# A change to a kernel

A Trainium2 kernel in Tile for eight cores. Each change is traced through the code before it is run; then its result is given, and at the end why.

## The inputs

From the reference program:

~~~python
D_MODEL = 1024
BATCH = 1
SEQ = 512
DEPTH = 2
HEAD_DIM = 64
MIX_WIDTH = D_MODEL
FOURIER_WIDTH = MIX_WIDTH // 2
N_HEADS = (MIX_WIDTH - FOURIER_WIDTH) // HEAD_DIM
N_KV_HEADS = 2
KV_GROUP = N_HEADS // N_KV_HEADS
WINDOW = 128
BLOCK = 128
ROPE_THETA = 10000.0
D_FF = 2816
CONV_WIDTH = 3
EPS = 1e-6
Q_COLS = N_HEADS * HEAD_DIM
KV_COLS = N_KV_HEADS * HEAD_DIM
IN_COLS = FOURIER_WIDTH + Q_COLS + 2 * KV_COLS
kernel_name = "hybrid_fourier_swa_convffn_encoder"
_drawn_inputs = setup_float32
def setup_float32(seed: int = 0) -> dict:
    key = jax.random.key(0)
    ks = jax.random.split(key, 16)
    f32 = jnp.float32
    res_scale = (2.0 * DEPTH) ** -0.5
    def nrm(k, shape, scale):
        return jax.random.normal(k, shape, f32) * scale
    return {
        "x": nrm(ks[0], (BATCH, SEQ, D_MODEL), 1.0),
        "norm1": 1.0 + nrm(ks[1], (DEPTH, D_MODEL), 0.02),
        "w_in": nrm(ks[2], (DEPTH, D_MODEL, IN_COLS), D_MODEL ** -0.5),
        "w_fourier": nrm(ks[3], (DEPTH, FOURIER_WIDTH, FOURIER_WIDTH), FOURIER_WIDTH ** -0.5),
        "b_fourier": nrm(ks[4], (DEPTH, FOURIER_WIDTH), 0.02),
        "q_norm": 1.0 + nrm(ks[5], (DEPTH, HEAD_DIM), 0.02),
        "k_norm": 1.0 + nrm(ks[6], (DEPTH, HEAD_DIM), 0.02),
        "sink": nrm(ks[7], (DEPTH, N_HEADS), 0.5),
        "g_fourier_out": 1.0 + nrm(ks[8], (DEPTH, FOURIER_WIDTH), 0.02),
        "g_attn_out": 1.0 + nrm(ks[9], (DEPTH, Q_COLS), 0.02),
        "w_o": nrm(ks[10], (DEPTH, MIX_WIDTH, D_MODEL), MIX_WIDTH ** -0.5 * res_scale),
        "norm2": 1.0 + nrm(ks[11], (DEPTH, D_MODEL), 0.02),
        "w_up": nrm(ks[12], (DEPTH, D_MODEL, 2 * D_FF), D_MODEL ** -0.5),
        "conv_w": nrm(ks[13], (DEPTH, CONV_WIDTH, 2 * D_FF), CONV_WIDTH ** -0.5),
        "conv_b": nrm(ks[14], (DEPTH, 2 * D_FF), 0.02),
        "w_down": nrm(ks[15], (DEPTH, D_FF, D_MODEL), D_FF ** -0.5 * res_scale),
    }
def setup_float32(seed=0):
    import zlib
    import numpy as np
    out = dict(_drawn_inputs(seed))
    spreads = {}
    factors = {'norm1': 3.169,
     'b_fourier': 3.3,
     'q_norm': 6.724,
     'k_norm': 7.362,
     'sink': 8.0,
     'g_fourier_out': 6.714,
     'g_attn_out': 5.834,
     'norm2': 5.515,
     'conv_b': 5.217}
    for name, (base, spread) in spreads.items():
        noise = np.random.default_rng([zlib.crc32(name.encode()), seed]).standard_normal(out[name].shape)
        drawn = base * np.exp(spread * noise) if base else spread * noise
        out[name] = __import__('jax').numpy.asarray(drawn.astype(out[name].dtype))
    for name, factor in factors.items():
        out[name] = (out[name] * factor).astype(out[name].dtype)
    return out
def setup_inputs():
    return {k: jnp.asarray(v).astype(jnp.bfloat16) for k, v in setup_float32(0).items()}
~~~

## The kernel

This version passes the check below.

~~~python
import numpy as np
import ml_dtypes
import concourse.bass as bass
from concourse import mybir
from concourse.libnrt import PhysicalAddress
from concourse.replica_groups import get_dma_mask_from_physical, logical_to_physical_core_id
BF = mybir.dt.bfloat16
HF = mybir.dt.float16
F32 = mybir.dt.float32
I32 = mybir.dt.int32
ACTF = mybir.ActivationFunctionType
ALU = mybir.AluOpType
ALL = ("core_a", "core_b", "hbm")
GROUPS = [list(range(8))]
NEG = -60000.0
CQ = 2.0 ** -20 / 1e-6
HS = (slice(0, 64), slice(64, 128))
def input_shard_spec():
    return {"w_down": (None, ALL, None), "x": (None, ALL, None)}
def _tok(r, f):
    return 64 * r + f
def _consts():
    bf = ml_dtypes.bfloat16
    n = 512
    own = np.array([[_tok(r, f) for f in range(64)] for r in range(8)])
    gtok = np.array([[[_tok(r, 4 * p + g) for g in range(4)] for p in range(16)] for r in range(8)]).reshape(128, 4)
    idx = np.arange(n)
    ang = 2.0 * np.pi * ((idx[:, None] * idx[None, :]) % n) / n
    C = np.cos(ang) / np.sqrt(n)
    S = np.sin(ang) / np.sqrt(n)
    dft = np.stack([C, -S], 0)[:, 0:128].reshape(2, 128, 128, 4).transpose(1, 3, 0, 2).copy()
    dft[:, 1] *= -1.0
    seq = np.zeros((8, 128, 4, 2, 64), np.float32)
    for r in range(8):
        seq[r, :, :, 0, :] = C[gtok][:, :, own[r]]
        seq[r, :, :, 1, :] = S[gtok][:, :, own[r]]
    d = 64
    inv = 1.0 / (10000.0 ** (np.arange(0, d, 2, dtype=np.float32) / d))
    a = own[:, None, :].astype(np.float32) * inv[None, :, None]
    cos = np.cos(a)
    sin = np.sin(a)
    cos64 = np.concatenate([cos, cos], 1)
    sin64 = np.concatenate([-sin, sin], 1)
    rope = np.stack([np.concatenate([cos64, cos64], 1), np.concatenate([sin64, sin64], 1)], 2)
    natural = own.reshape(-1)
    maskT = np.where(np.abs(own[:, :, None] - natural[None, None, :]) <= 128, 0.0, NEG)
    seld = np.zeros((128, 112), np.float32)
    for p in range(128):
        seld[p, 48 + p % 16] = 1.0
    return {
        "seld": seld.astype(bf),
        "dft": dft.reshape(128, -1).astype(np.float16),
        "seq": seq.reshape(8 * 128, 512).astype(np.float16),
        "rope": rope.reshape(8 * 128, 128).astype(np.float32),
        "maskT": maskT.reshape(8 * 64, 512).astype(np.float16),
    }
def kernel(tc, ins, outs):
    nc = tc.nc
    K = {k: nc.inline_tensor(v, name="cst_" + k) for k, v in _consts().items()}
    out = outs[0]
    from contextlib import ExitStack
    with ExitStack() as st:
        cp = st.enter_context(tc.sbuf_pool(name="const", bufs=1))
        wp = st.enter_context(tc.sbuf_pool(name="wts", bufs=1))
        ap = st.enter_context(tc.sbuf_pool(name="act", bufs=1))
        tp = st.enter_context(tc.sbuf_pool(name="tmp", bufs=1))
        tq = st.enter_context(tc.sbuf_pool(name="tmp2", bufs=2))
        pools = {t: st.enter_context(tc.psum_pool(name="ps" + t, bufs=n)) for t, n in (("a", 2), ("t", 4), ("b", 1), ("s", 1))}
        def ct(shape, dt, name):
            return cp.tile(shape, dt, name=name)
        dma = nc.sync.dma_start
        eye = ct([128, 128], BF, "eye")
        nc.gpsimd.memset(eye[:], 1.0)
        nc.gpsimd.affine_select(out=eye[:], in_=eye[:], compare_op=ALU.is_equal, fill=0.0, base=0,
                                pattern=[[-1, 128]], channel_multiplier=1)
        eye = eye[:]
        mats = ct([128, 4, 128], BF, "mats")
        perm, blk64, dupm, swpm = [mats[:, i, :] for i in range(4)]
        ev = eye.rearrange("p (a b c) -> p a b c", a=2, b=2)
        pv4 = perm.rearrange("p (a b c) -> p a b c", a=2, b=2)
        for b_ in range(2):
            nc.gpsimd.tensor_copy(pv4[:, :, b_], ev[:, :, 1 - b_])
        nc.gpsimd.tensor_copy(dupm.rearrange("p (a b) -> p a b", a=2), eye[:, 0:64].unsqueeze(1).to_broadcast([128, 2, 64]))
        nc.gpsimd.tensor_copy(swpm.rearrange("p (a b) -> p a b", a=2), perm[:, 0:64].unsqueeze(1).to_broadcast([128, 2, 64]))
        nc.vector.memset(blk64, 0.0)
        for o in (slice(0, 64), slice(64, 128)):
            nc.vector.memset(blk64[o, o], 1.0 / 64)
        selw = ct([128, 136], HF, "selw")
        nc.vector.memset(selw[:], 0.0)
        for i2 in range(2):
            nc.vector.memset(selw[64 * i2:64 * i2 + 64, 8 + i2:9 + i2], 1.0 / 64)
        bck = ct([128, 4, 128], HF, "bck")
        nc.vector.memset(bck[:], 0.0)
        cmat = ct([128, 5, 128], BF, "cmat")
        one1k, one512, c30, epsm, epsq = [cmat[:, i, :] for i in range(5)]
        hi = float(ml_dtypes.bfloat16(1e-6))
        for ap_, v in ((one1k, 1.0 / 1024), (epsm, 0.0), (epsm[0:1], hi), (epsm[32:33], 1e-6 - hi),
                       (one512, 1.0 / 512), (c30, 2.0 ** -30), (epsq, 0.0), (epsq[0:1], hi * 2.0 ** -20),
                       (epsq[32:33], (1e-6 - hi) * 2.0 ** -20)):
            nc.vector.memset(ap_, v)
        prowq = ct([4, 64], BF, "prowq")
        prow1 = ct([16, 128], BF, "prow1")
        nc.scalar.dma_start(out=prow1[:], in_=ins["norm1"][:, :].rearrange("l (k p) -> (l k) p", p=128))
        xr = ct([64, 1024], BF, "xr")
        dma(out=xr[:], in_=ins["x"][0])
        prow2 = ct([16, 128], BF, "prow2")
        upad = [ct([128, 514], HF, f"upad{i}") for i in range(2)]
        for u_ in upad:
            nc.vector.memset(u_[:], 0.0)
        prow = ct([128, 128], BF, "prow")
        nc.gpsimd.memset(prow[:], 0.0)
        W = [{}, {}]
        for l in range(2):
            W[l]["up"] = wp.tile([128, 8, 2, 352], BF, name=f"wup{l}")
            W[l]["dn"] = wp.tile([128, 3, 1024], BF, name=f"wdn{l}")
        def load_in(l, parts, us=(0, 4)):
            wi = ins["w_in"][l].rearrange("(k p) c -> p k c", p=128)
            res = []
            for nm in parts:
                lo, n = {"kv": (1024, 256), "u": (0, 512), "q": (512, 512)}[nm]
                if nm not in W[l]:
                    W[l][nm] = wp.tile([128, 8, n], BF, name="w" + nm)
                d = 8 if nm == "kv" else 4
                for c in (0,) if nm == "kv" else us:
                    res.append(dma(out=W[l][nm][:, c:c + d, :], in_=wi[:, c:c + d, lo:lo + n]))
            return res
        bfp = [ct([128, 512], BF, f"bfp{l}") for l in range(2)]
        for l in range(2):
            nc.gpsimd.memset(bfp[l][:], 0.0)
        def load_f(l):
            W[l]["f"] = wp.tile([128, 4, 512], BF, name="wf")
            return [dma(out=W[l]["f"][:, m:m + 2], in_=ins["w_fourier"][l].rearrange("(p m) c -> p m c", m=4)[:, m:m + 2])
                    for m in (0, 2)] + [dma(out=bfp[l][0:1, :], in_=ins["b_fourier"][l:l + 1, :])]
        def load_oa(l, hhs=(0, 1)):
            if "oa" not in W[l]:
                W[l]["oa"] = wp.tile([128, 4, 1024], BF, name="woa")
            return [dma(out=W[l]["oa"][64 * hh:64 * hh + 64],
                        in_=ins["w_o"][l, 512 + 256 * hh:768 + 256 * hh, :].rearrange("(i d) c -> d i c", d=64))
                    for hh in hhs]
        def load_of(l, es=(0, 1)):
            if "of" not in W[l]:
                W[l]["of"] = wp.tile([128, 4, 1024], BF, name="wof")
            return [dma(out=W[l]["of"][:, :, 512 * e:512 * e + 512],
                        in_=ins["w_o"][l, 0:512, 512 * e:512 * e + 512].rearrange("(k p) c -> p k c", p=128)) for e in es]
        def load_up(l, gvs=(0, 1), ks_=((0, 8),)):
            wu_ = ins["w_up"][l].rearrange("(k p) f -> p k f", p=128)
            return [dma(out=W[l]["up"][:, k0:k1, gv, :], in_=wu_[:, k0:k1, bass.ds(pid * 352 + 2816 * gv, 352)])
                    for gv in gvs for k0, k1 in ks_]
        def load_dn(l):
            wd_ = ins["w_down"][l]
            return [dma(out=W[l]["dn"][:, 0:2, :], in_=wd_[0:256, :].rearrange("(j p) c -> p j c", p=128)),
                    dma(out=W[l]["dn"][0:96, 2, :], in_=wd_[256:352, :])]
        load_in(0, ["kv"])
        load_in(0, ["q"], (0,))
        dma(out=prowq[0:2, :], in_=ins["q_norm"][:, :])
        dma(out=prowq[2:4, :], in_=ins["k_norm"][:, :])
        sinkb = ct([128, 16], BF, "sinkb")
        sk = ins["sink"].tensor if hasattr(ins["sink"], "tensor") else ins["sink"]
        dma(out=sinkb[:], in_=bass.AP(tensor=sk, offset=0, ap=[[0, 128], [1, 16]]))
        pid = nc.sync.partition_id()
        rope = ct([128, 2, 64], F32, "rope")
        dma(out=rope[:].rearrange("p a b -> p (a b)"), in_=K["rope"][bass.ds(pid * 128, 128), :])
        load_in(0, ["q"], (4,))
        seq = ct([128, 2, 576], HF, "seq")
        kkt = ct([128, 2, 2, 512], HF, "kkt")
        kk = [[kkt[:, l, hh, :] for hh in range(2)] for l in range(2)]
        qq = ct([128, 2, 4, 64], HF, "qq")
        def load_mask(l):
            return [dma(out=kkt[o, l, hh, :], in_=K["maskT"][bass.ds(pid * 64, 64), :])
                    for hh, o in ((0, slice(64, 128)), (1, slice(0, 64)))]
        load_in(0, ["u"])
        load_mask(0)
        dft = ct([128, 4, 2, 128], HF, "dft")
        crow = ct([8, 2, 352], BF, "crow")
        def load_dft():
            r = [dma(out=seq[:, 0, 0:512], in_=K["seq"][bass.ds(pid * 128, 128), :])]
            r += [dma(out=dft[:].rearrange("p a b c -> p (a b c)"), in_=K["dft"][:, :])]
            return r + load_f(0)
        seld = ct([128, 112], BF, "seld")
        eyef = ct([128, 128], F32, "eyef")
        def load_rows():
            d_ = dma
            d_(out=prow[32:40, :], in_=ins["g_fourier_out"][:, :].rearrange("l (k p) -> (l k) p", p=128))
            for hh in range(2):
                d_(out=prow[40:48, 64 * hh:64 * hh + 64],
                   in_=ins["g_attn_out"][:, 256 * hh:256 * hh + 256].rearrange("l (i d) -> l i d", d=64))
            d_(out=prow2[:], in_=ins["norm2"][:, :].rearrange("l (k p) -> (l k) p", p=128))
        def load_rest():
            r = []
            r.append(dma(out=crow[0:6], in_=ins["conv_w"][:, :, :].rearrange("l t (g c) -> (l t) g c", g=2)[:, :, bass.ds(pid * 352, 352)]))
            r.append(dma(out=crow[6:8], in_=ins["conv_b"][:, :].rearrange("l (g c) -> l g c", g=2)[:, :, bass.ds(pid * 352, 352)]))
            return r + load_oa(0) + load_of(0) + load_up(0, (0,))
        ones64 = ct([128, 64], BF, "ones64")
        nc.vector.memset(ones64[:], 1.0)
        dum = ct([128, 4], F32, "dum")
        selb_eye = ct([128, 128], HF, "eyh")
        def psum(shape, dt=F32, tag="a"):
            return pools[tag].tile(shape, dt, name="p" + tag, tag=tag)
        def warm(n, tag="t"):
            pw = psum([128, 512], F32, tag)
            for _ in range(n):
                nc.tensor.matmul(pw[:], eye, mats[:, 0:4, :], start=True, stop=True)
        def gate(d, on=None):
            tc.add_manual_dep(d.ins, (on or cc.last_trigger).ins.name,
                              mybir.DependencyInfo(mybir.DependencyClass.Sync, mybir.DependencyReason.DATA),
                              reason="bulk load after the send")
        def chain(ops):
            for a_, b_ in zip(ops, ops[1:]):
                tc.add_manual_dep(b_.ins, a_.ins.name, mybir.DependencyInfo(
                    mybir.DependencyClass.NoSync, mybir.DependencyReason.SCHED_ONLY), reason="order")
        st.enter_context(tc.manual_schedule(engines={mybir.EngineType.PE, mybir.EngineType.Activation, mybir.EngineType.Pool}))
        nc.scalar.activation(dum[:, 2:3], ones64[:, 0:1], ACTF.Abs_reciprocal_sqrt)
        xT = ap.tile([128, 8, 64], F32, name="xT0")
        xps = []
        for e in (1, 0):
            pt = psum([128, 4, 64], BF)
            for k in range(4):
                nc.tensor.transpose(pt[:, k, :], xr[:, 512 * e + 128 * k:512 * e + 128 * k + 128], eye[0:64, 0:64])
            xps.insert(0, pt)
        for e in range(2):
            nc.vector.tensor_copy(xT[:, 4 * e:4 * e + 4], xps[e][:])
        pn_ = psum([128, 16], BF, "s")
        nc.tensor.transpose(pn_[:], prow1[:], eye[0:16, 0:16])
        par1 = ct([128, 16], F32, "par1")
        nc.vector.tensor_copy(par1[:], pn_[:])
        warm(2)
        nc.gpsimd.tensor_copy(bck[0:8].rearrange("p j (h c) -> p (j h) c", h=2),
                              eye[0:8, 0:8].unsqueeze(2).to_broadcast([8, 8, 64]))
        sinkf = ct([128, 8], F32, "sinkf")
        nsink = ct([128, 8], F32, "nsink")
        par = ct([128, 128], F32, "par")
        cpar = ct([128, 6, 8], F32, "cpar")
        ctab = ct([128, 2, 2, 2, 64], F32, "ctab")
        def params_qk(mid):
            parq = ct([64, 4], BF, "parq")
            pp_ = psum([64, 4], BF, "t")
            nc.tensor.transpose(pp_[:], prowq[:], eye[0:4, 0:4])
            nc.vector.tensor_copy(parq[:], pp_[:])
            mid()
            pq_ = psum([128, 2, 4], F32, "t")
            for a_ in range(2):
                nc.tensor.matmul(pq_[:, a_, :], (dupm, swpm)[a_][0:64, :], parq[:], start=True, stop=True)
            gq = ct([128, 2, 4], F32, "gq")
            nc.vector.tensor_copy(gq[:], pq_[:])
            for l in range(2):
                for qi in (1, 0):
                    for cs in range(2):
                        nc.gpsimd.tensor_scalar(ctab[:, l, qi, cs, :], rope[:, cs, :],
                                                gq[:, cs, 2 * qi + l:2 * qi + l + 1],
                                                (0.125 if qi == 0 else 1.0) * (CQ ** 0.5 if l else 1.0), ALU.mult, ALU.mult)
        def params_sink():
            for i2 in range(2):
                hs = slice(64 * i2, 64 * i2 + 64)
                src = sinkb[hs].rearrange("p (c i) -> p i c", i=2)[:, i2]
                nc.gpsimd.tensor_copy(sinkf[hs], src)
                nc.gpsimd.tensor_scalar(nsink[hs], src, -1.0, None, ALU.mult)
        def params_rest():
            pp_ = psum([128, 128], BF, "t")
            nc.tensor.transpose(pp_[:], prow[:], eye)
            nc.vector.tensor_copy(par[:], pp_[:])
        par2 = ct([128, 16], F32, "par2")
        def params_norm2():
            pp_ = psum([128, 16], BF, "t")
            nc.tensor.transpose(pp_[:], prow2[:], eye[0:16, 0:16])
            nc.vector.tensor_copy(par2[:], pp_[:])
        def params_conv():
            pc_ = psum([128, 6, 8], BF, "t")
            for gv in range(2):
                for j in range(3):
                    sz = 128 if j < 2 else 96
                    nc.tensor.transpose(pc_[0:sz, 3 * gv + j, :], crow[:, gv, 128 * j:128 * j + sz], eye[0:8, 0:8])
            cv_, pv_ = [t_[:].rearrange("p (g j) c -> p g j c", g=2) for t_ in (cpar, pc_)]
            nc.scalar.copy(cv_[:, :, 0:2], pv_[:, :, 0:2])
            nc.scalar.copy(cv_[0:96, :, 2], pv_[0:96, :, 2])
        def newton(pss, out_dt, name):
            v = tp.tile([128, 64], F32, name="nv_" + name)
            y = tp.tile([128, 64], F32, name="ny_" + name)
            z = tp.tile([128, 64], out_dt, name="nz_" + name)
            t = tp.tile([128, 64], F32, name="nt_" + name)
            V = nc.vector
            V.tensor_scalar(y[:].bitcast(I32), pss.bitcast(I32), -0.5, 1597463007.0, ALU.mult, ALU.add)
            for it in range(2):
                V.tensor_tensor(t[:], y[:], y[:], ALU.mult)
                V.scalar_tensor_tensor(t[:], t[:], -0.5, pss, ALU.mult, ALU.mult)
                V.scalar_tensor_tensor((z if it else y)[:], t[:], 1.5, y[:], ALU.add, ALU.mult)
            return z
        def root(pss, out_dt, name):
            z = tp.tile([128, 64], out_dt, name="rz_" + name)
            nc.scalar.activation(z[:], pss, ACTF.Abs_reciprocal_sqrt)
            return z
        def norm(src, nk, ones, g, hname, rs_fn=root, nwarm=0, after=None, each=None, parts=None, pre=None, mid=None, psq=None, first=None, nsum=1):
            sq = tp.tile([128, nk, 64], BF, name="sq" + str(nk))
            xg = tp.tile([128, nk, 64], F32, name="xg" + str(nk))
            pss = psum([128, 2, 64], F32, "s")
            nc.tensor.matmul(pss[:, 0:nsum], epsm, ones64[:].unsqueeze(1).to_broadcast([128, nsum, 64]), start=True, stop=False)
            pre2 = pss[:, 1]
            pss = pss[:, 0]
            parts = parts or ([(0, 4)] if nk == 4 else [(0, 4), (4, 8)])
            for k0, k1 in parts:
                sl, hk = slice(k0, k1), k1 - k0
                nc.scalar.activation(sq[:, sl], psq[:] if psq and k0 else src[:, sl], ACTF.Square)
                xo_ = (nc.gpsimd if nk == 8 and not (psq and k0 == 0) else nc.vector).tensor_tensor(
                    xg[:, sl], src[:, sl], g[:, sl].unsqueeze(2).to_broadcast([128, hk, 64]), ALU.mult)
                if first:
                    chain([first, xo_])
                for k in range(k0, k1):
                    nc.tensor.matmul(pss, ones, sq[:, k, :], start=False, stop=(nsum == 1 and k1 == parts[-1][1] and k == k1 - 1))
            if pre:
                pre()
                pre(pre2)
            if mid:
                mid()
            if nwarm:
                warm(nwarm)
            rs = rs_fn(pss, F32, "n")
            if after:
                after()
            h = ap.tile([128, nk, 64], HF, name=hname)
            hk = nk // 2
            for e in range(2):
                sl = slice(hk * e, hk * e + hk)
                nc.vector.tensor_tensor(h[:, sl], xg[:, sl], rs[:].unsqueeze(1).to_broadcast([128, hk, 64]), ALU.mult)
                if each:
                    each(e, h[:, sl])
            return h
        def dummy(f, col):
            nc.scalar.activation(dum[:, col:col + 1], ones64[:, 0:1], f)
        uvs = [ap.tile([128, 321], BF, name=f"uvs{l}") for l in range(2)]
        uvg = [ap.tile([128, 2, 4, 328], BF, name=f"uvg{l}") for l in range(2)]
        ks = [ap.tile([128, 64], HF, name=f"ks{l}") for l in range(2)]
        hg = [ap.tile([128, 4096], BF, name=f"hg{l}") for l in range(2)]
        def hgp(l, k0, n):
            return hg[l][:, 512 * k0:512 * k0 + 512 * n].rearrange("p (r k f) -> p r k f", r=8, k=n)
        rsg = [ap.tile([128, 8, 64], F32, name=f"rsg{l}") for l in range(2)]
        dp = [ap.tile([128, 2048], BF, name=f"dp{e}") for e in range(2)]
        dg = [ap.tile([128, 2, 2048], BF, name=f"dg{l}") for l in range(2)]
        og = [dg[0][0:64].rearrange("p e c -> p (e c)"), hg[0][0:64]]
        oq = [o[:, 2048 * i:2048 * i + 2048].rearrange("p (r c) -> p r c", r=8) for o in og for i in range(2)]
        shared = [t for l in range(2) for t in (uvg[l][:], kk[l][0][0:64], kk[l][1][64:128], hg[l][:], rsg[l][:], dg[l][:])]
        cc = st.enter_context(tc.collective(replica_groups=GROUPS, shared_outs=shared, sems=25))
        semi = iter(cc.sems)
        def bcast(dst, src, prev=None, hold=False, **kw):
            s, inc, dsts = prev or (next(semi), 0, [])
            inc += cc.remote_dma_broadcast_einops(dst, src, remote_sem=s, **kw)
            dsts = dsts + [dst]
            if not hold:
                cc.wait_inc(s, inc, acquire=dsts)
            return s, inc, dsts
        def split(src):
            xs = [tp.tile([128, 8, 64], BF, name=f"uc{i}") for i in range(2)]
            nc.gpsimd.tensor_copy(xs[0][:], src[:])
            nc.gpsimd.tensor_tensor(xs[1][:], src[:], xs[0][:], ALU.subtract)
            return xs
        for l in range(2):
            w = W[l]
            nc.gpsimd.memset(uvs[l][:, 64:65], 1.0)
            if l == 0:
                h = norm(xT[:], 8, one1k, par1[:, 0:8], "h1", nwarm=2, parts=[(4, 8), (0, 4)], psq=xps[1])
            else:
                h = ap.tile([128, 8, 64], BF, name="h1b")
                sq1 = tp.tile([128, 8, 64], BF, name="sq8")
                dv = []
                for px, sl in pxs:
                    dv.append(nc.vector.tensor_tensor(h[:, sl], px[:], par1[:, 8 + sl.start:8 + sl.stop].unsqueeze(2)
                                            .to_broadcast(list(px[:].shape)), ALU.mult))
                    nc.scalar.activation(sq1[:, sl], px[:], ACTF.Square)
                rsc = tp.tile([128, 1], F32, name="rsc")
                def rms1():
                    psc = psum([128, 1], F32, "s")
                    for hs in HS:
                        nc.tensor.matmul(psc[hs], ones64[:], epsm[:, 0:1], start=True, stop=False)
                    for k in range(8):
                        for hs in HS:
                            nc.tensor.matmul(psc[hs], sq1[:, k, :], one1k[:, 0:1], start=False, stop=(k == 7))
                    nc.scalar.activation(rsc[:], psc[:], ACTF.Abs_reciprocal_sqrt)
            def tok_copy(dst, src):
                if l == 0:
                    return nc.scalar.copy(dst, src)
                return nc.scalar.activation(dst, src, ACTF.Copy, scale=rsc[:])
            sqi, qkss = {}, []
            def eps_sum(tag="s"):
                pss = psum([128, 64], F32, tag)
                nc.tensor.matmul(pss[:], (epsm, epsq)[l], ones64[:], start=True, stop=False)
                for k in range(8 * l):
                    nc.tensor.matmul(pss[:], c30, sq1[:, k, :], start=False, stop=False)
                qkss.append(pss[:])
            def rotate(psx, n, qi, sumw):
                kb = tp.tile([128, n, 64], HF, name=f"kb{n}")
                sq = tp.tile([128, n, 64], (HF, BF)[l], name=f"sqk{n}")
                nc.scalar.copy(kb[:], psx[:])
                nc.scalar.activation(sq[:], psx[:], ACTF.Square, scale=CQ ** 0.5 if l else 1.0)
                t1 = tp.tile([128, n, 64], F32, name=f"t1_{n}")
                t2 = tp.tile([128, n, 64], F32, name=f"t2_{n}")
                cb = [ctab[:, l, qi, cs, :].unsqueeze(1).to_broadcast([128, n, 64]) for cs in range(2)]
                nc.vector.tensor_tensor(t1[:], kb[:], cb[0], ALU.mult)
                def sums():
                    prot = psum([128, n, 64], F32, "t")
                    nc.tensor.matmul(prot[:].rearrange("p a b -> p (a b)"), perm, kb[:].rearrange("p a b -> p (a b)"),
                                     start=True, stop=True)
                    pss = qkss.pop(0)
                    for i in range(n):
                        nc.tensor.matmul(pss, sumw(i), sq[:, i, :], start=False, stop=(i == n - 1))
                    nc.vector.tensor_tensor(t2[:], prot[:], cb[1], ALU.mult)
                    nc.vector.tensor_tensor(t1[:], t1[:], t2[:], ALU.add)
                    return pss
                return t1, sums
            psk = psum([128, 1, 64])
            for k in range(8):
                nc.tensor.matmul(psk[:, 0, :], w["kv"][:, k, 0:128], h[:, k, :], start=(k == 0), stop=(k == 7))
            psv = psum([128, 64], F32, "bt"[l])
            if l:
                eps_sum()
            def v_proj():
                for k in range(8):
                    for hh, hs in enumerate(HS):
                        nc.tensor.matmul(psv[hs], h[:, k, :], w["kv"][:, k, 128 + 64 * hh:192 + 64 * hh],
                                         start=(k == 0), stop=(k == 7))
            if l == 0:
                for hh, o in ((0, slice(64, 128)), (1, slice(0, 64))):
                    nc.gpsimd.tensor_scalar(qq[o, hh], eye[o, o].unsqueeze(1).to_broadcast([64, 4, 64]), -NEG, None, ALU.mult)
                nc.gpsimd.tensor_copy(eyef[:], eye)
                params_qk(v_proj)
            tk, ksums = rotate(psk, 1, 1, lambda i: blk64)
            if l:
                for px, sl in pxs:
                    dv.append(nc.vector.tensor_copy(xT[:, sl], px[:]))
                chain(dv)
                xsp = split(xT)
            def k_chain():
                pssk = ksums()
                rk = root(pssk, F32, "k")
                sqi["k"] = nc.vector.tensor_tensor(ks[l][:], tk[:, 0, :], rk[:], ALU.mult)
                bk = None
                for hh in range(2):
                    hs = slice(64 * hh, 64 * hh + 64)
                    bk = bcast(kk[l][hh][hs, :].rearrange("p (r f) -> p r f", r=8), ks[l][hs, :], prev=bk, hold=(hh == 0),
                               repeat="R p f -> S p R f")
            def q_proj(mid=None):
                psq = psum([128, 4, 64])
                for i in range(4):
                    if i == 2 and mid:
                        mid()
                    for hh in range(2):
                        c0 = 256 * hh + 64 * i
                        for k in range(8):
                            nc.tensor.matmul(psq[64 * hh:64 * hh + 64, i, :], w["q"][:, k, c0:c0 + 64],
                                             h[:, k, :], start=(k == 0), stop=(k == 7))
                return rotate(psq, 4, 0, lambda i: selw[:, 8 - 2 * i:136 - 2 * i])
            def q_sums(qsums, dummy_=True):
                pssq = qsums()
                rq = root(pssq, HF, "q")
                if dummy_:
                    dummy(ACTF.Exp, 3)
                return rq
            def q_out(tq_, rq):
                pbk = psum([128, 4, 64], F32, "t")
                for i in range(4):
                    nc.tensor.matmul(pbk[:, i, :], bck[:, i, :], rq[:], start=True, stop=True)
                for hh in range(2):
                    hs = slice(64 * hh, 64 * hh + 64)
                    nc.vector.tensor_tensor(qq[hs, hh], tq_[hs], pbk[hs], ALU.mult)
            ui = []
            def u_proj(mid=None):
                psu = psum([128, 2, 128], F32, "b")
                for k in range(8):
                    if k == 4 and mid:
                        mid()
                    for e, hs in enumerate(HS):
                        wu = w["ub"][:, k, 256 * e:256 * e + 256] if l else \
                            w["u"][:, k, :].rearrange("p (a b c) -> p b a c", a=2, b=2)[:, e]
                        nc.tensor.matmul(psu[hs], h[:, k, :], wu, start=(k == 0), stop=(k == 7))
                if l:
                    tok_copy(uvs[l][:, 65:321], psu[:].rearrange("p a b -> p (a b)"))
                    dummy(ACTF.Exp, 3)
                else:
                    uc = tp.tile([128, 2, 128], F32, name="uc0")
                    nc.scalar.copy(uc[:], psu[:])
                    nc.gpsimd.tensor_tensor(uvs[l][:, 65:193], uc[:, 0], uc[:, 1], ALU.add)
                    ui.append(nc.gpsimd.tensor_tensor(uvs[l][:, 193:321], uc[:, 0], uc[:, 1], ALU.subtract))
                for e, hs in enumerate(HS):
                    bcast(uvg[l][:, e, :, 0:321], uvs[l][hs], repeat="R (p g) c -> S (R p) g c", sizes={"g": 4})
            if l == 0:
                eps_sum()
                k_chain()
                params_sink()
                nc.gpsimd.tensor_copy(selb_eye[:], eye)
                tok_copy(uvs[l][:, 0:64], psv[:])
                for d in load_dft():
                    gate(d, sqi["k"])
                load_rows()
                warm(2)
                tq_, qsums = q_proj()
                warm(1)
                eps_sum()
                rq = q_sums(qsums)
                warm(1)
                q_out(tq_, rq)
                u_proj()
            else:
                v_proj()
                k_chain()
                for d in load_of(1, (0,)):
                    gate(d, sqi["k"])
                tq_, qsums = q_proj()
                def q_mid():
                    eps_sum("t")
                    rqs.append(q_sums(qsums, dummy_=False))
                    rms1()
                    tok_copy(uvs[l][:, 0:64], psv[:])
                rqs = []
                u_proj(q_mid)
                q_out(tq_, rqs[0])
            def dft_seq(e):
                if e == 0:
                    psz.extend(psum([128, 2, 128], F32, t_) for t_ in "bs")
                for c, uses in list(enumerate((((0, 0), (2, 0)), ((1, 2), (3, 0)), ((0, 0), (2, 2)), ((1, 1), (3, 1)))))[2 * e:2 * e + 2]:
                    for g in range(4):
                        tabs = (seq[:, 0, 128 * g:128 * g + 128], seq[:, :, 128 * g + 64:128 * g + 128],
                                seq[:, 1, 64 + 128 * g:192 + 128 * g])
                        for m, t_ in uses:
                            nc.tensor.matmul(psz[m // 2][:, m % 2, :], uvg[l][:, e, g, 65 + 128 * (c - 2 * e):193 + 128 * (c - 2 * e)], tabs[t_],
                                             start=(c == 0 and g == 0 and m % 2 == 0), stop=(c == 3 and g == 3 and m % 2 == 1))
                if e:
                    for i in range(2):
                        z_ = (nc.vector.tensor_copy if i == 0 else nc.scalar.copy)(zt[:, 2 * i:2 * i + 2], psz[i][:])
            psz = []
            zt = tp.tile([128, 4, 128], HF, name="zt")
            def dft_feat():
                psf = psum([128, 4, 64], F32, "b")
                for m in range(4):
                    for cs in range(2):
                        nc.tensor.matmul(psf[:, m, :], dft[:, m, cs, :], zt[:, m, 64 * cs:64 * cs + 64],
                                         start=(cs == 0), stop=(cs == 1))
                fb = tp.tile([128, 4, 64], HF, name="fb")
                nc.vector.tensor_copy(fb[:], psf[:])
                return fb
            mx = tp.tile([128, 4], F32, name="mx")
            mf = tp.tile([128, 4], F32, name="mf")
            es = tp.tile([128, 4], F32, name="es")
            ps_ = tp.tile([128, 4], F32, name="psum_")
            den = tp.tile([128, 4], F32, name="den")
            pS, P, PT, nm = [], [], [], []
            def scores(ix):
                hh, p = ix // 2, ix % 2
                pS.append(psum([128, 512], F32, "aatt"[ix]))
                nc.tensor.matmul(pS[ix][:], qq[:, hh, 2 * p:2 * p + 2, :], kk[l][hh], start=True, stop=True)
                cs_ = slice(ix, ix + 1)
                nm.append([nc.vector.tensor_reduce(mx[:, cs_], pS[ix][:], mybir.AxisListType.X, ALU.max),
                           nc.vector.scalar_tensor_tensor(mf[:, cs_], mx[:, cs_], -1.0, nsink[:, 4 * l + ix:4 * l + ix + 1],
                                                          ALU.mult, ALU.min)])
            def expo(ix):
                P.append(tp.tile([128, 512], BF, name=f"P{ix}"))
                nc.scalar.activation(P[ix][:], pS[ix][:], ACTF.Exp, bias=mf[:, ix:ix + 1], accum_out=ps_[:, ix:ix + 1])
            def turn(ix):
                pt_ = psum([128, 4, 128], BF, "t")
                for g in range(4):
                    nc.tensor.transpose(pt_[:, g, :], P[ix][:].rearrange("p (q g) -> p g q", g=4)[:, g], eye)
                PT.append(tp.tile([128, 4, 128], BF, name=f"PT{ix}"))
                (nc.scalar.copy if ix == 3 - l else nc.vector.tensor_copy)(PT[ix][:], pt_[:])
            for ix in range(4):
                scores(ix)
            if l == 1:
                for d in load_of(1, (1,)) + load_up(1, (0,), ((4, 8),)) + load_up(1, (1,)) + load_dn(1):
                    gate(d)
            if l == 0:
                for d in load_rest():
                    gate(d, ui[0])
                nc.scalar.activation(seq[:, 1, 64:576], seq[:, 0, 0:512], ACTF.Copy, scale=-1.0)
            chain([nm[0][0], nm[0][1], nm[1][0], nm[1][1], nm[2][0], nm[2][1], nm[3][0], nm[3][1]])
            if l == 0:
                warm(5)
            else:
                dft_seq(0)
            for ix in range(4):
                expo(ix)
            nc.vector.tensor_tensor(es[:], sinkf[:, 4 * l:4 * l + 4], mf[:], ALU.add)
            def sink():
                nc.vector.tensor_tensor(den[:], ps_[:], es[:], ALU.add)
                nc.vector.reciprocal(den[:], den[:])
            if l == 0:
                nc.scalar.activation(es[:], es[:], ACTF.Exp)
                sink()
            turn(0)
            if l == 0:
                dft_seq(0)
                turn(1)
            dft_seq(1)
            for ix in range(2 - l, 4):
                turn(ix)
            if l:
                nc.scalar.activation(es[:], es[:], ACTF.Exp)
            dummy(ACTF.Abs_reciprocal_sqrt, 2)
            fb = dft_feat()
            if l:
                sink()
            if l == 0:
                params_rest()
                params_norm2()
            psf_ = {}
            for k0 in (0, 4):
                psf_[k0] = psum([128, 4, 64], F32, "t")
            def residual(k0):
                k1, pso = k0 + 4, psf_[k0]
                if l == 0:
                    for k in range(k0, k1):
                        nc.tensor.matmul(pso[:, k - k0, :], xr[:, 128 * k:128 * k + 128], eye[0:64, 0:64],
                                         start=(k == k0), stop=False)
                else:
                    for i, xp in enumerate(xsp):
                        nc.tensor.matmul(pso[:], eye, xp[:, k0:k1], start=(i == 0), stop=False)
            pY = psum([128, 2, 2, 65], F32, "a")
            for hh in range(2):
                for p in range(2):
                    for g in range(4):
                        nc.tensor.matmul(pY[:, p, hh, :], PT[2 * hh + p][:, g, :],
                                         uvg[l][:, hh, g, 0:65],
                                         start=(g == 0 and hh == 0 and p == 0),
                                         stop=(g == 3 and hh == 1 and p == 1))
            residual(0)
            psy = psum([128, 4, 64], F32, "b")
            for m in range(4):
                nc.tensor.matmul(psy[:, m, :], bfp[l][:, 128 * m:128 * m + 128], ones64[:], start=True, stop=False)
                for c in range(4):
                    nc.tensor.matmul(psy[:, m, :], w["f"][:, c, 128 * m:128 * m + 128], fb[:, c, :],
                                     start=False, stop=(c == 3))
            yq = tp.tile([128, 2, 2, 64], HF, name="yq")
            nc.vector.tensor_tensor(yq[:], pY[:, :, :, 0:64], den[:].rearrange("q (hh p) -> q p hh", p=2).unsqueeze(3).to_broadcast([128, 2, 2, 64]), ALU.mult)
            yas = []
            for c in range(2):
                ya = psum([128, 4, 64], HF, "t")
                for p in range(2):
                    nc.tensor.transpose(ya[:, 2 * p:2 * p + 2, :].rearrange("p a b -> p (a b)"),
                                        yq[:, p].rearrange("q h d -> q (h d)"), selb_eye[:])
                yas.append(ya)
            residual(4)
            yan = ap.tile([128, 4, 64], HF, name="yan")
            yo = nc.vector.tensor_tensor(yan[:], yas[1][:], par[:, 40 + 4 * l:44 + 4 * l].unsqueeze(2).to_broadcast([128, 4, 64]),
                                    ALU.mult)
            sqa = tp.tile([128, 4, 64], BF, name="sqa")
            sa = []
            def attn_sq(pss=None):
                if pss is None:
                    nc.scalar.activation(sqa[:], yas[0][:], ACTF.Square)
                    return
                sa.append(pss)
                for k in range(4):
                    nc.tensor.matmul(pss, one512, sqa[:, k, :], start=False, stop=(k == 3))
            yfn = norm(psy[:], 4, one512, par[:, 32 + 4 * l:36 + 4 * l], "yfn", pre=attn_sq, first=yo, nsum=2)
            ra = root(sa[0], F32, "a")
            x2 = ap.tile([128, 8, 64], F32, name="x2")
            ta = tp.tile([128, 8, 64], F32, name="ta")
            psa = []
            for e in range(2):
                pso = psum([128, 4, 64], F32, "a")
                for m in range(4):
                    for c in range(4):
                        m0 = 512 * e + 128 * m
                        nc.tensor.matmul(pso[:, m, :], w["oa"][:, c, m0:m0 + 128], yan[:, c, :],
                                         start=(c == 0), stop=(c == 3))
                psa.append(pso)
            for e in range(2):
                sl = slice(4 * e, 4 * e + 4)
                nc.vector.tensor_tensor(ta[:, sl], psa[e][:], ra[:].unsqueeze(1).to_broadcast([128, 4, 64]), ALU.mult)
            sq2 = tp.tile([128, 8, 64], BF, name="sq8")
            hx = ap.tile([128, 8, 64], BF, name="hx")
            pss2 = psum([128, 64], F32, "s")
            g2 = par2[:, 8 * l:8 * l + 8]
            dv = []
            for e in range(2):
                sl = slice(4 * e, 4 * e + 4)
                pso = psf_[4 * e]
                for m in range(4):
                    for c in range(4):
                        m0 = 512 * e + 128 * m
                        nc.tensor.matmul(pso[:, m, :], w["of"][:, c, m0:m0 + 128], yfn[:, c, :],
                                         start=False, stop=(c == 3 and m == 3))
                dv.append(nc.vector.tensor_tensor(x2[:, sl], ta[:, sl], pso[:], ALU.add))
                for k0, n in (((0, 2), (2, 2)), ((4, 4),))[e]:
                    sk_ = slice(k0, k0 + n)
                    dv.append(nc.vector.tensor_tensor(hx[:, sk_], x2[:, sk_], g2[:, sk_].unsqueeze(2).to_broadcast([128, n, 64]),
                                                      ALU.mult))
                    bcast(hgp(l, k0, n), hx[:, sk_], repeat="R p k f -> S p R k f")
                if l == 0 and e == 0:
                    gate(load_up(0, (1,), ((0, 4),))[0], dv[-1])
                nc.scalar.activation(sq2[:, sl], x2[:, sl], ACTF.Square)
            chain(dv)
            nc.tensor.matmul(pss2[:], epsm, ones64[:], start=True, stop=False)
            for k in range(8):
                nc.tensor.matmul(pss2[:], one1k, sq2[:, k, :], start=False, stop=(k == 7))
            rs2 = tp.tile([128, 64], F32, name="rs2")
            rso = nc.scalar.activation(rs2[:], pss2[:], ACTF.Abs_reciprocal_sqrt)
            if l == 0:
                gate(load_up(0, (1,), ((4, 8),))[0], rso)
            bcast(rsg[l][:], rs2[:], repeat="R p f -> S p R f")
            if l == 0:
                x2s = split(x2)
            dummy(ACTF.Silu, 0)
            if l == 0:
                params_conv()
            if l == 0:
                for d in load_dn(0) + [dma(out=seld[:], in_=K["seld"][:, :])] + load_in(1, ["kv", "q", "u"]) + load_mask(1) + load_f(1) + load_up(1, (0,), ((0, 4),)):
                    gate(d)
            tiles = [(0, 0), (1, 0), (2, 0), (0, 1), (1, 1), (2, 1)]
            pu = {}
            def up(ti, k0, n):
                j, gv = tiles[ti]
                sz = 128 if j < 2 else 96
                if k0 == 0:
                    pu[ti] = psum([128, 512], F32, "t")
                for k in range(k0, k0 + n):
                    c0, w_ = (0, 2) if k < 2 else (2, 2) if k < 4 else (4, 4)
                    nc.tensor.matmul(pu[ti][0:sz, :], w["up"][:, k, gv, 128 * j:128 * j + sz], hgp(l, c0, w_)[:, :, k - c0],
                                     start=(k == 0), stop=(k == 7))
            acts, cvs = [], {}
            dvo, fin = {}, []
            def conv(ti):
                j, gv = tiles[ti]
                sz = 128 if j < 2 else 96
                cp_ = cpar[0:sz, 3 * gv + j, :]
                ctap = [cp_[:, 3 * l + t:3 * l + t + 1] for t in range(3)]
                u = upad[ti % 2][0:sz]
                t = (tq.tile([128, 512], HF, name="cv1") if gv else tp.tile([128, 512], HF, name=("PT2", "PT3", "cv0")[j]))[0:sz]
                ta_, tb_ = [tp.tile([128, 512], HF, name=n_ + str(ti % 2))[0:sz] for n_ in ("P", "PT")]
                V = nc.vector
                dvo["u", ti] = V.tensor_tensor(u[:, 1:513], pu[ti][0:sz], rsg[l][0:sz].rearrange("p r f -> p (r f)"), ALU.mult)
                if ti != 3:
                    nc.scalar.activation(t, u[:, 1:513], ACTF.Identity, bias=cp_[:, 6 + l:7 + l], scale=ctap[1])
                if ti in (0, 1, 3):
                    nc.scalar.activation(ta_, u[:, 0:512], ACTF.Copy, scale=ctap[0])
                    if ti == 3:
                        nc.scalar.activation(t, u[:, 1:513], ACTF.Identity, bias=cp_[:, 6 + l:7 + l], scale=ctap[1])
                else:
                    dvo["a", ti] = V.tensor_scalar(ta_, u[:, 0:512], ctap[0], None, ALU.mult)
                dvo["b", ti] = V.tensor_scalar(tb_, u[:, 2:514], ctap[2], None, ALU.mult)
                if ti < 5:
                    nc.gpsimd.tensor_tensor(ta_, ta_, tb_, ALU.add)
                def finish():
                    if ti == 5:
                        at = tp.tile([128, 512], BF, name=f"at{j}")
                        hv = [slice(0, 256), slice(256, 512)]
                        for i in range(2):
                            dvo["sS"[i], ti] = V.tensor_tensor(ta_[:, hv[i]], ta_[:, hv[i]], tb_[:, hv[i]], ALU.add)
                        for i in range(2):
                            dvo["tT"[i], ti] = V.tensor_tensor(t[:, hv[i]], t[:, hv[i]], ta_[:, hv[i]], ALU.add)
                        for i in range(2):
                            av = [at[0:sz].rearrange("p (t r a) -> p r t a", t=4, r=8)[:, 4 * i:4 * i + 4]] + \
                                [a_.rearrange("p (r t a) -> p r t a", t=4, r=8)[:, 4 * i:4 * i + 4] for a_ in (cvs[j], t)]
                            dvo["mM"[i], ti] = V.tensor_tensor(*av, ALU.mult)
                        acts.append(at)
                        return
                    dvo["t", ti] = V.tensor_tensor(t, t, ta_, ALU.add)
                    if gv == 0:
                        cvs[j] = t
                        return
                    at = tp.tile([128, 512], BF, name=f"at{j}")
                    av = [at[0:sz], cvs[j], t]
                    av = [av[0].rearrange("p (t r a) -> p r t a", t=4, r=8)] + \
                        [a_.rearrange("p (r t a) -> p r t a", t=4, r=8) for a_ in av[1:]]
                    sqi['am'] = dvo["m", ti] = V.tensor_tensor(*av, ALU.mult)
                    acts.append(at)
                fin.append(finish)
                for _ in range((0, 0, 1, 1, 2, 2)[ti]):
                    fin.pop(0)()
                if 2 <= ti < 5:
                    nc.scalar.activation(cvs[ti - 2], cvs[ti - 2], ACTF.Silu)
            for k0 in (0, 2):
                for ti in range(3):
                    up(ti, k0, 2)
            for ti in range(6):
                if ti >= 3:
                    up(ti, 0, 4)
                up(ti, 4, 4)
                conv(ti)
            chain([dvo[n_[0], int(n_[1])] for n_ in "u0 b0 u1 b1 u2 t0 b2 a2 u3 t1 b3 t2 u4 t3 b4 a4 m3 u5 t4 b5 m4 a5 s5 S5 t5 T5 m5 M5".split()])
            dummy(ACTF.Abs_reciprocal_sqrt, 2)
            pds = {}
            def down(m, js):
                if js[0] == 0:
                    pds[m] = psum([128, 2, 256], F32, "aabstttt"[m])
                for j in js:
                    sz = 128 if j < 2 else 96
                    for i in range(2):
                        t0, d0 = 128 * (2 * (m % 2) + i), 256 * (m // 2)
                        nc.tensor.matmul(pds[m][:, i], acts[j][0:sz, t0:t0 + 128], w["dn"][0:sz, j, d0:d0 + 256],
                                         start=(j == 0 and i == 0), stop=(j == 2 and i == 1))
            if l == 0:
                W[1]["ub"] = wp.tile([128, 8, 512], HF, name="wub")
                def butterfly(eng, e, i, after=None):
                    o_ = eng.tensor_tensor(W[1]["ub"][:, :, 256 * e + 128 * i:256 * e + 128 * i + 128],
                                           W[1]["u"][:, :, 128 * e:128 * e + 128],
                                           W[1]["u"][:, :, 256 + 128 * e:384 + 128 * e], (ALU.add, ALU.subtract)[i])
                    if after:
                        gate(o_, after)
                butterfly(nc.gpsimd, 0, 0)
            def evac(m):
                dst = dp[m // 4][:, 512 * (m % 4):512 * (m % 4) + 512]
                return (nc.vector.tensor_copy if m % 2 and m < 7 else nc.scalar.copy)(dst, pds[m][:].rearrange("p a b -> p (a b)"))
            for j in range(2):
                for m in range(7 - j):
                    down(m, (j,))
            held = None
            for m in range(8):
                down(m, (2,) if m < 6 else (1, 2) if m < 7 else (0, 1, 2))
                last = evac(m)
                if m % 2 or m == 0:
                    e = m // 4
                    cs_ = slice(512 * (m % 4) - 512 * (m > 1), 512 * (m % 4) + 512)
                    held = bcast(dg[l][:, e, cs_], dp[e][:, cs_], prev=held if m == 1 or (l == 0 and m == 3) else None,
                                 hold=(m == 0 or (l == 0 and m == 1)), rearrange="R (S a) c -> S (R a) c", sizes={"a": 16})
            if l == 0:
                for d in load_oa(1):
                    gate(d)
                butterfly(nc.vector, 0, 1, last)
                butterfly(nc.vector, 1, 0, last)
                butterfly(nc.gpsimd, 1, 1, last)
            if l:
                x2t = w["ub"][:].rearrange("p k c -> p (k c)").bitcast(F32)[:, 0:512].rearrange("p (e c) -> p e c", e=2)
                for e in range(2):
                    pt_ = psum([128, 256], F32, "a")
                    for i, hs in enumerate(HS):
                        for k in range(2):
                            nc.tensor.transpose(pt_[hs, 128 * k:128 * k + 128], x2[:, 4 * e + 2 * i + k, :], eyef[:])
                    nc.scalar.copy(x2t[:, e], pt_[:])
            if l == 0:
                xT = ap.tile([128, 8, 64], F32, name="xT1")
                pxs = []
                for k0, k1 in ((0, 4), (4, 6), (6, 8)):
                    px = psum([128, k1 - k0, 64], F32, "t" if k0 else "b")
                    for i, xp in enumerate(x2s):
                        nc.tensor.matmul(px[:], eye, xp[:, k0:k1], start=(i == 0), stop=False)
                    pxs.append((px, slice(k0, k1)))
                warm(2)
                for px, sl in pxs:
                    k0, k1 = sl.start, sl.stop
                    e, n = k0 // 4, k1 - k0
                    for t in range(4):
                        for k in range(n):
                            c0 = 1024 * ((k0 + k) % 4 // 2) + 256 * t + 128 * (k % 2)
                            nc.tensor.matmul(px[:, k, :], dg[l][:, e, c0:c0 + 128], seld[:, 48 - 16 * t:112 - 16 * t],
                                             start=False, stop=(t == 3 and k == n - 1))
                    if k1 < 8:
                        warm(1)
                continue
            xo = ap.tile([128, 2, 256], BF, name="xo")
            for q in range(4):
                e, hs = q // 2, HS[q % 2]
                px = psum([128, 256], F32, "aabs"[q])
                for t in range(4):
                    c0 = 1024 * (q % 2) + 256 * t
                    nc.tensor.matmul(px[hs], seld[:, 48 - 16 * t:112 - 16 * t], dg[l][:, e, c0:c0 + 256],
                                     start=(t == 0), stop=(t == 3))
                nc.vector.tensor_tensor(xo[hs, e], x2t[hs, e], px[hs], ALU.add)
                if q == 1:
                    nc.sync.dma_start(out=out[0, 0:64, 0:512].rearrange("r (i c) -> i r c", i=2), in_=xo[:, 0])
            osem = [next(semi) for _ in range(4)]
            for arm in tc.SwitchCoreId([mybir.EngineType.Pool]):
                rank = arm.logical % 8
                chip = [logical_to_physical_core_id(arm.logical - rank + r_, arm.node_id_4) for r_ in range(8)]
                masks = [get_dma_mask_from_physical(c_, chip[0]) for c_ in chip]
                to = PhysicalAddress.from_phys(chip[0], node_id=arm.node_id_4)
                for i in range(4):
                    cc.remote_dma(oq[i][:, rank, :], xo[HS[i % 2], i // 2], remote_sem=osem[i], pid=to.pnc,
                                  routing_id=to.rid, dma_engine_mask=masks[rank])
                if rank == 0:
                    for i in range(4):
                        cc.wait_inc(osem[i], sum(bin(m_).count("1") for m_ in masks), acquire=[oq[i]])
            for i in range(4):
                o = 1 - i // 2
                nc.sync.dma_start(out=out[0, 64 * o:512, 256 * i:256 * i + 256].rearrange("(r f) c -> f r c", f=64), in_=oq[i][:, o:8])
~~~

## The check

Each version is built for the chip and then run in the instruction-level simulator with its race detector on. The run must end, and the outputs must be finite and agree with the reference within bounds. A version can fail by a data race, a semaphore race, a deadlock, NaN or inf, wrong values, a read of memory that it has not written, or a refusal by the build. The simulator fills memory that was never written with NaN and refuses most reads of bytes that still belong to an earlier tile. Tile gives a tile its slot at its first write; tiles of one tag take their slots in the order in which the code first writes them, while other ready work may be reordered; a deadlock over slots is found when the kernel is built. The race detector takes semaphore waits and drains, with what follows from them, as order. Queue order serves between TensorE's matmuls and transposes, except in the row-tile case below; on another engine it does not order a compute instruction's write after an earlier compute instruction's read, whatever the distance. It also counts as data races, when nothing orders them, two engines on one PSUM bank and 32-partition quadrant, reads included; two matmuls from different row tiles of one tiling mode into one bank and quadrant; and two Pool instructions in which different Q7 cores both read or both write the same 16 partitions, the cores being counted from each operand's start partition. A wait on an engine's compute instruction covers its earlier compute instructions. Most reads of SBUF or PSUM bytes last written under another tensor's name are refused, padding included.

## Change 1, to the kernel above

~~~diff
--- before.py
+++ after.py
@@ -720,7 +720,7 @@
                 ctap = [cp_[:, 3 * l + t:3 * l + t + 1] for t in range(3)]
                 u = upad[ti % 2][0:sz]
                 t = (tq.tile([128, 512], HF, name="cv1") if gv else tp.tile([128, 512], HF, name=("PT2", "PT3", "cv0")[j]))[0:sz]
-                ta_, tb_ = [tp.tile([128, 512], HF, name=n_ + str(ti % 2))[0:sz] for n_ in ("P", "PT")]
+                ta_, tb_ = [tp.tile([128, 512], HF, name=n_ + str(ti % 4))[0:sz] for n_ in ("P", "PT")]
                 V = nc.vector
                 dvo["u", ti] = V.tensor_tensor(u[:, 1:513], pu[ti][0:sz], rsg[l][0:sz].rearrange("p r f -> p (r f)"), ALU.mult)
                 if ti != 3:
~~~

### Trace

1. The diff has one hunk, in `conv(ti)`: the names of the scratch tiles `ta_` and `tb_` change from `n_ + str(ti % 2)` to `n_ + str(ti % 4)`. This touches the tags P0 to P3 and PT0 to PT3 of pool `tp`, which has `bufs=1`. No shape, dtype, PSUM bank or semaphore line changes.

2. Names by trip. Before, `ti` 0 to 5 used P0/PT0, P1/PT1, P0/PT0, P1/PT1, P0/PT0, P1/PT1. After, they use P0/PT0, P1/PT1, P2/PT2, P3/PT3, P0/PT0, P1/PT1. All eight names already exist from attention: `P.append(tp.tile([128, 512], BF, name=f"P{ix}"))` and `PT.append(tp.tile([128, 4, 128], BF, name=f"PT{ix}"))`, each 1024 bytes per partition. The new tiles are [128, 512] HF, also 1024 bytes. SBUF therefore does not grow, and no operand changes dtype, memory or start partition.

3. Could P2 and P3 still be held by attention? Their last readers are the transposes in `turn(2)` and `turn(3)`, which precede `pY` and everything in the feed-forward part. Those tiles are released long before `conv(2)`, so the P half closes there.

4. Who else uses PT2 and PT3? The line above the change reads `tp.tile([128, 512], HF, name=("PT2", "PT3", "cv0")[j])` for `gv == 0`. With `tiles = [(0, 0), (1, 0), (2, 0), (0, 1), ...]`, trip 0 takes PT2 for its `t`, trip 1 takes PT3, and trip 2 takes cv0. So within the same loop PT2 holds trip 0's convolution value.

5. How long does trip 0's `t` live? It is first written by ACT's `ActivationFunctionType.Identity` activation in trip 0. `finish` for trip 0 writes it (`t0`) and sets `cvs[0] = t`. ACT then runs `nc.scalar.activation(cvs[ti - 2], cvs[ti - 2], ACTF.Silu)` in trip 2. Its last reader is the product of tile 3, `sqi['am'] = dvo["m", ti] = V.tensor_tensor(*av, ALU.mult)`, entry `m3`, because tile 3 is `(0, 1)` with `j = 0`.

6. When is `m3` issued? The pop counts are `(0, 0, 1, 1, 2, 2)`: trip 2 pops finish 0, trip 3 pops finish 1, trip 4 pops finishes 2 and 3, and trip 5 pops 4 and 5. So `m3` is traced in trip 4.

7. Trip 2 now allocates `tb_` as PT2. Its first write is `dvo["b", ti] = V.tensor_scalar(tb_, u[:, 2:514], ctap[2], None, ALU.mult)`, entry `b2`. With one slot, `b2` needs the release of trip 0's `t`, and that release depends on all its accessors, `m3` included.

8. Might the scheduler move `m3` ahead of `b2`? The chain string is "u0 b0 u1 b1 u2 t0 b2 a2 u3 t1 b3 t2 u4 t3 b4 a4 m3 ...". `chain` adds an edge from each entry to the next, so `m3` comes ten entries after `b2` on VectorE. Thus `b2` waits for the slot, the slot waits for `m3`, and `m3` waits for `b2`. That is a cycle.

9. Is the chain the only link closing it? `m3` reads tile 3's `t`, which `t3` finishes from `ta_`, which Pool's `nc.gpsimd.tensor_tensor(ta_, ta_, tb_, ALU.add)` of trip 3 writes. Pool is under `manual_schedule`, so that add follows trip 2's add, which reads `tb_` written by `b2`. The cycle exists by data and Pool order as well.

10. The same for PT3: `b3` in trip 3 needs the slot of trip 1's `t`, whose last reader is `m4`, traced in trip 5 and placed after `b3` in the chain. This is a second cycle of the same kind.

11. Could the new tile instead overwrite the live value and give wrong numbers? With `bufs=1`, Tile allocates a slot only after the earlier tile of the tag is released, so the write is withheld. The old names PT0 and PT1 never met the PT2/PT3 held by `t`, so the earlier version had no such cycle.

12. Weighing: space, operand legality and the P tags close. The slot cycle on PT2 in layer 0's `conv(2)` holds on every schedule and is met while the kernel is built, before any value is computed. The forecast is a deadlock over slots.

Verdict before the run: it deadlocks (chance of passing: 3 in 100).

### Result

The version deadlocked.

~~~text
concourse.bass_interp.DeadlockException: Deadlock detected!
Tile PT2_866 (needed by I-870, InstTensorScalarPtr from kernel.py::734) is waiting for a slot of tag 'PT2' (without tag= or offset=, a tile's tag is its name) of pool 'tmp' (bufs=1); all of that tag's slots are held by PT2_840.
If the tiles on a line above must be live at the same time, raise bufs= for their tag or give some of them another tag.
Core 0, ins I-869, InstTensorScalarPtr from kernel.py::733 deadlocked waiting for instruction I-870, InstTensorScalarPtr from kernel.py::734 to start in instruction I-869
Core 0, ins I-871, InstTensorTensor from kernel.py::736 deadlocked waiting for instruction I-870, InstTensorScalarPtr from kernel.py::734 to complete in instruction I-871
Core 0, ins I-871, InstTensorTensor from kernel.py::736 deadlocked waiting for instruction I-869, InstTensorScalarPtr from kernel.py::733 to complete in instruction I-871
Core 0, ins I-886, InstTensorTensor from kernel.py::725 deadlocked waiting for instruction I-869, InstTensorScalarPtr from kernel.py::733 to start in instruction I-886
Core 0, ins I-887, InstActivation from kernel.py::729 deadlocked waiting for instruction I-886, InstTensorTensor from kernel.py::725 to complete in instruction I-887
Core 0, ins I-888, InstActivation from kernel.py::731 deadlocked waiting for instruction I-886, InstTensorTensor from kernel.py::725 to complete in instruction I-888
Core 0, ins I-888, InstActivation from kernel.py::731 deadlocked waiting for instruction I-887, InstActivation from kernel.py::729 to start in instruction I-888
Core 0, ins I-889, InstTensorScalarPtr from kernel.py::734 deadlocked waiting for instruction I-886, InstTensorTensor from kernel.py::725 to complete in instruction I-889
Core 0, ins I-889, InstTensorScalarPtr from kernel.py::734 deadlocked waiting for instruction I-891, InstTensorTensor from kernel.py::751 to start in instruction I-889
Core 0, ins I-890, InstTensorTensor from kernels/tile_own_ae
~~~

## Trying a fix

Steps 5 to 8 found this fault. PT2_840 is trip 0's `t`; PT2_866 is trip 2's `tb_`, first written by I-870 (line 734, `b2`). I-869 is `a2`, I-871 Pool's add, I-886 `u3`. Step 10 covers PT3; the same edit moves both. The message is cut.

~~~diff
--- before.py
+++ after.py
@@ -720,5 +720,5 @@
                 ctap = [cp_[:, 3 * l + t:3 * l + t + 1] for t in range(3)]
                 u = upad[ti % 2][0:sz]
-                t = (tq.tile([128, 512], HF, name="cv1") if gv else tp.tile([128, 512], HF, name=("PT2", "PT3", "cv0")[j]))[0:sz]
+                t = (tq.tile([128, 512], HF, name="cv1") if gv else tp.tile([128, 512], HF, name=("t1_4", "t2_4", "cv0")[j]))[0:sz]
                 ta_, tb_ = [tp.tile([128, 512], HF, name=n_ + str(ti % 4))[0:sz] for n_ in ("P", "PT")]
                 V = nc.vector
~~~

The long-lived `t` tiles leave PT2 and PT3, so `b2` and `b3` wait only for attention's reads. `t1_4` and `t2_4` are 1024 bytes per partition, idle from `q_out` until layer 1's `rotate`, which follows `m3` and `m4`; SBUF stays equal. The four-way rotation remains. P0, P1, PT0 and PT1 return in trips 4 and 5, after their readers in the chain. An unforeseen slot or ordering dependence is the small remaining risk. Chance of passing: 93 in 100.

The patched version was refused by the build.

~~~text
(Matmult: I-1776)Source Kernel "test_kernel:timed_kernel"File "kernel.py",line 822 [INTERNAL_ERROR] [NCC_IBIR151] PSUM partition on transpose matrix multiplication outputs must be 0, got partition 64 instead! - Please open a support ticket at https:/issues/new. You may also be able to obtain more information using the 'XLA_IR_DEBUG' and 'XLA_HLO_DEBUG' environment variables.
~~~

### A second try, on top of the first

The slot deadlock no longer appears; the build reached I-1776 at line 822 and refused it. Counting from `dvo["u", ti]` at 725, line 822 is the layer-1 `nc.tensor.transpose(pt_[hs, ...], x2[...], eyef[:])`. With `i = 1`, `hs` is `slice(64, 128)`, so a transpose output starts at PSUM partition 64 where NCC_IBIR151 demands 0. Neither patch touches that line, and the printed kernel passed with it; the message does not explain that difference. Every other printed transpose writes from partition 0. The repair tried here puts the same values on partitions 64 to 127 without transpose mode. An ordinary matmul with data stationary and identity moving gives `x2.T`; bf16 products already write `psq` and `psu` there. `split` supplies the high and low halves, as for `residual`.

~~~diff
--- before.py
+++ after.py
@@ -816,9 +816,12 @@
             if l:
                 x2t = w["ub"][:].rearrange("p k c -> p (k c)").bitcast(F32)[:, 0:512].rearrange("p (e c) -> p e c", e=2)
+                x2p = split(x2)
                 for e in range(2):
                     pt_ = psum([128, 256], F32, "a")
                     for i, hs in enumerate(HS):
                         for k in range(2):
-                            nc.tensor.transpose(pt_[hs, 128 * k:128 * k + 128], x2[:, 4 * e + 2 * i + k, :], eyef[:])
+                            for j, xp in enumerate(x2p):
+                                nc.tensor.matmul(pt_[hs, 128 * k:128 * k + 128], xp[:, 4 * e + 2 * i + k, :], eye,
+                                                 start=(j == 0), stop=(j == 1))
                     nc.scalar.copy(x2t[:, e], pt_[:])
             if l == 0:
~~~

No transpose is left above partition 0. Each of eight column blocks gets a high product that overwrites and a low one that adds before the next group starts, so clearing bits harms no sum. `uc0` and `uc1` were last read by layer 1's `residual`, and no space is added. Two bf16 halves keep about 16 bits, ample for a bf16 output. The risk is another refusal or a hidden fault further on, since the earlier pass is unexplained. Chance of passing: 82 in 100.

The patched version passed the check.

The pass confirms both patches together; it was not run on a chip. They cure the fault for the check and keep both four-way rotations, at the cost of a Pool split, extra products and an unread `eyef`. Why the original kernel's line passed stays unexplained. "after their readers in the chain" is false for PT0 and PT1, read by Pool; "bf16 products already write `psq` and `psu`" fails for `psu`, which mixes in `HF` in both layers, and holds for `psq` in layer 1 only: in layer 0 its moving operand `h` is `HF`.

## Why change 1 failed

The rule that decides the slot fault is in the message: one slot per tag, and a tag equal to the name. Before the change, scratch tiles used PT0 and PT1 and never met the long-lived `t` tiles in PT2 and PT3. After it, `b2` needs the slot that trip 0's `t` holds until `m3` has read it, and `m3` must come after `b2`. The second refusal has its own rule, also in its message: as the message puts it for this transpose of `F32` data, the output must start at PSUM partition 0. An ordinary product is outside that refusal, and the final pass agrees. The runs do not explain why the kernel before the change passed with the same transpose.

On a chip. The build stops while the instructions are being ordered, so no program exists and nothing reaches a chip.

On a chip. The build stops, so no program exists and nothing reaches a chip. The build stops while the instructions are being ordered, so no program exists and nothing reaches a chip.

The trace in hindsight. The forecast of a deadlock over slots was right. Steps 4 to 8 decided it, and step 8's count, "ten entries after `b2`", holds: the string runs b2, a2, u3, t1, b3, t2, u4, t3, b4, a4, m3, and the positions of `b2` and `m3` are 7 and 17. The PT3 cycle of step 10 follows from the printed code, but the message as printed names only PT2, so no run shows it separately; the patched version has neither, because the `t` tiles of trips 0 and 1 use `t1_4` and `t2_4`. The trace did not look at the later transpose to partition 64, which the change does not touch.

To carry over. When a change puts a tile under another tag, list the other tiles of that tag. With `bufs=1`, the new tile's first write waits for the release of the tile of that tag just before it, so no access of that earlier tile may be forced to come after this write, be it by a chain, by data or by an engine's fixed order.
